# A change to a kernel

A Trainium2 kernel in Tile. Each change is traced through the code before it is run; then its result is given, and at the end why.

## The inputs

From the reference program:

~~~python
D_MODEL = 1024
BATCH = 1
SEQ = 256
DEPTH = 2
D_MIX = D_MODEL
D_RG = D_MIX // 2
RG_BLOCKS = 8
RG_BLOCK_W = D_RG // RG_BLOCKS
CONV_W = 4
RG_C = 8.0
GLA_HEADS = 4
GLA_VD = D_MIX - D_RG
GLA_KD = GLA_VD // 2
GLA_DK = GLA_KD // GLA_HEADS
GLA_DV = GLA_VD // GLA_HEADS
GLA_RANK = 16
GLA_TAU = 16.0
GLA_CHUNK = 64
D_IN = 2 * D_RG + 2 * GLA_KD + 2 * GLA_VD + GLA_RANK
D_FF = 2816
N_EXPERTS = 8
TOP_K = 2
N_DENSE = (DEPTH + 1) // 2
N_MOE = DEPTH // 2
EPS = 1e-6
kernel_name = "hybrid_rglru_gla_moe_adaln_trunk"
_drawn_inputs = setup_inputs
def setup_inputs(seed: int = 0) -> dict:
    key = jax.random.key(seed)
    ks = jax.random.split(key, 32)
    def nrm(k, shape, scale):
        return scale * jax.random.normal(k, shape, jnp.float32)
    a0 = jax.random.uniform(ks[13], (DEPTH, D_RG), jnp.float32, 0.9, 0.999)
    a_root = a0 ** (1.0 / RG_C)
    rg_lambda = jnp.log(a_root) - jnp.log1p(-a_root)
    return {
        "x": nrm(ks[0], (BATCH, SEQ, D_MODEL), 1.0),
        "c": nrm(ks[1], (BATCH, D_MODEL), 1.0),
        "ada_w": nrm(ks[2], (DEPTH, D_MODEL, 6 * D_MODEL), 0.5 * D_MODEL ** -0.5),
        "ada_b": nrm(ks[3], (DEPTH, 6 * D_MODEL), 0.01),
        "norm_mix_g": 1.0 + nrm(ks[4], (DEPTH, D_MODEL), 0.05),
        "norm_ffn_g": 1.0 + nrm(ks[5], (DEPTH, D_MODEL), 0.05),
        "w_in": nrm(ks[6], (DEPTH, D_MODEL, D_IN), D_MODEL ** -0.5),
        "rg_conv_w": nrm(ks[7], (DEPTH, CONV_W, D_RG), CONV_W ** -0.5),
        "rg_conv_b": nrm(ks[8], (DEPTH, D_RG), 0.01),
        "rg_wa": nrm(ks[9], (DEPTH, RG_BLOCKS, RG_BLOCK_W, RG_BLOCK_W), RG_BLOCK_W ** -0.5),
        "rg_ba": nrm(ks[10], (DEPTH, D_RG), 0.01),
        "rg_wx": nrm(ks[11], (DEPTH, RG_BLOCKS, RG_BLOCK_W, RG_BLOCK_W), RG_BLOCK_W ** -0.5),
        "rg_bx": nrm(ks[12], (DEPTH, D_RG), 0.01),
        "rg_lambda": rg_lambda,
        "gla_wg2": nrm(ks[14], (DEPTH, GLA_RANK, GLA_KD), GLA_RANK ** -0.5),
        "gla_bg": nrm(ks[15], (DEPTH, GLA_KD), 0.1),
        "gla_norm_g": 1.0 + nrm(ks[16], (DEPTH, GLA_DV), 0.05),
        "w_out": nrm(ks[17], (DEPTH, D_MIX, D_MODEL), D_MIX ** -0.5),
        "ffn_w1": nrm(ks[18], (N_DENSE, D_MODEL, D_FF), D_MODEL ** -0.5),
        "ffn_w3": nrm(ks[19], (N_DENSE, D_MODEL, D_FF), D_MODEL ** -0.5),
        "ffn_w2": nrm(ks[20], (N_DENSE, D_FF, D_MODEL), D_FF ** -0.5),
        "router_w": nrm(ks[21], (N_MOE, D_MODEL, N_EXPERTS), D_MODEL ** -0.5),
        "moe_w1": nrm(ks[22], (N_MOE, N_EXPERTS, D_MODEL, D_FF), D_MODEL ** -0.5),
        "moe_w3": nrm(ks[23], (N_MOE, N_EXPERTS, D_MODEL, D_FF), D_MODEL ** -0.5),
        "moe_w2": nrm(ks[24], (N_MOE, N_EXPERTS, D_FF, D_MODEL), D_FF ** -0.5),
        "final_g": 1.0 + nrm(ks[25], (D_MODEL,), 0.05),
    }
def setup_inputs(seed=0):
    import zlib
    import numpy as np
    out = dict(_drawn_inputs(seed))
    spreads = {}
    factors = {'rg_conv_b': 4.403, 'rg_ba': 64.0, 'rg_bx': 44.518, 'gla_bg': 3.915, 'gla_norm_g': 3.926}
    for name, (base, spread) in spreads.items():
        noise = np.random.default_rng([zlib.crc32(name.encode()), seed]).standard_normal(out[name].shape)
        drawn = base * np.exp(spread * noise) if base else spread * noise
        out[name] = __import__('jax').numpy.asarray(drawn.astype(out[name].dtype))
    for name, factor in factors.items():
        out[name] = (out[name] * factor).astype(out[name].dtype)
    return out
~~~

## The kernel

This version passes the check below. Parts that the changes do not touch are left out, as marked.

~~~python
from contextlib import ExitStack
import concourse.bass as bass
import concourse.tile as tile
from concourse import mybir
from concourse._compat import with_exitstack
from concourse.masks import make_identity
F32 = mybir.dt.float32
F32R = mybir.dt.float32r
BF16 = mybir.dt.bfloat16
I32 = mybir.dt.int32
AF = mybir.ActivationFunctionType
ALU = mybir.AluOpType
AX = mybir.AxisListType
PSUM = bass.MemoryType.PSUM
P = 128
SEQ, D, DEPTH = 256, 1024, 2
NT = SEQ // P
KD = D // P
DFF = 2816
KF = DFF // P
NE = 8
EPS = 1e-6
TAU = 16.0
RAW_BUFS = 6
SPLIT_BUFS = 5
HOLD = 5
_COLS = {}
def _plan_cols():
    off = 0
    for name, n in (
        ("nmg", 16), ("nfg", 16), ("cT", 8), ("convw", 32), ("convb", 8), ("ba", 8),
        ("bx", 8), ("lam", 8), ("bg", 4), ("glag", 2), ("rw", 64),
    ):
        _COLS[name] = (off, n)
        off += n
    return off
NCOLS = _plan_cols()
@with_exitstack
# ... lines 39 to 59 left out
):
    nc = tc.nc
    pe, dve, act, pool = nc.tensor, nc.vector, nc.scalar, nc.gpsimd
    cst = ctx.enter_context(tc.tile_pool(name="cst", bufs=1))
    wk = ctx.enter_context(tc.tile_pool(name="wk", bufs=2))
    rawp = ctx.enter_context(tc.tile_pool(name="rawp", bufs=RAW_BUFS))
    splp = ctx.enter_context(tc.tile_pool(name="splp", bufs=SPLIT_BUFS))
    front = ctx.enter_context(ExitStack())
    pre = front.enter_context(tc.tile_pool(name="pre", bufs=1))
    psa = ctx.enter_context(tc.tile_pool(name="psa", bufs=4, space=PSUM))
    psb = ctx.enter_context(tc.tile_pool(name="psb", bufs=2, space=PSUM))
    psm = ctx.enter_context(tc.tile_pool(name="psm", bufs=2, space=PSUM))
    uid = [0]
    def nm(s):
        uid[0] += 1
        return f"{s}{uid[0]}"
    def pa():
        return psa.tile([P, 512], F32, tag="a", name=nm("pa"))
    def pb():
        return psb.tile([P, 512], F32, tag="b", name=nm("pb"))
    def pm():
        return psm.tile([P, 512], F32, tag="m", name=nm("pm"))
    def const(shape, dt, name, pl=cst):
        return pl.tile(shape, dt, tag=name, name=name)
    def load(ap):
        t = rawp.tile([P, 2048], F32, tag="raw", name=nm("raw"))
        nc.sync.dma_start(t[:], ap)
        return t
    def split(src, n=1024):
        hi = splp.tile([P, 1024], F32R, tag="whi", name=nm("whi"))
        lo = splp.tile([P, 1024], F32R, tag="wlo", name=nm("wlo"))
        with ExitStack() as order:
            if held["n"] > 0:
                held["n"] -= 1
                for i in held["behind"]:
                    order.enter_context(tc.issue_after(i.ins))
            act.activation(hi[:, :n], src, AF.Copy)
            dve.tensor_tensor(lo[:, :n], src, hi[:, :n].bitcast(F32), op=ALU.subtract)
        return hi, lo
    held = {"n": 0, "behind": []}
    def hold(n, *behind):
        held.update(n=n, behind=list(behind))
    def mm3(ps, l_hi, l_lo, r_hi, r_lo, first, last):
        pe.matmul(ps, l_hi, r_hi, start=first, stop=False)
        pe.matmul(ps, l_hi, r_lo, start=False, stop=False)
        pe.matmul(ps, l_lo, r_hi, start=False, stop=last)
    cv = const([P, NCOLS], F32, "cv")
    act.dma_start(cv[:], cols)
    xs = const([P, NT, D], F32, "xs")
    def col(name, i, n=1):
        o = _COLS[name][0] + i
        return cv[:, o:o + n]
    ident = const([P, P], F32, "ident")
# ... lines 113 to 129 left out
    act.activation(e_[:], lam, AF.Abs)
    act.activation(e_[:], e_[:], AF.Exp, scale=-1.0)
    dve.tensor_scalar(s_[:], e_[:], 2.0, None, op0=ALU.add)
    dve.reciprocal(s_[:], s_[:])
# ... lines 134 to 145 left out
    pool.memset(ones[:], 1.0)
    keep = const([P, SEQ], F32, "keep", pre)
    pool.memset(keep[:], 1.0)
    pool.memset(keep[:].rearrange("p (c i) -> p c i", i=64)[:, :, 0:1], 0.0)
# ... lines 150 to 156 left out
    def transpose(o, i):
        pe.transpose(o, i, ident[:i.shape[0], :i.shape[0]])
    gate_m = const([P, D], F32, "gate_m", pre)
    gate_f = const([P, D], F32, "gate_f")
    mod = {}
    def ada_group(layer, g, on_dve=False):
        bias = pre.tile([P, 512], F32, tag="abias", name=nm("abias"), bufs=2)
        for j in range(4):
            o = g * 2048 + j * 512
            act.dma_start(bias[32 * j:32 * j + 32, :],
                          ada_b[layer:layer + 1, o:o + 512].to_broadcast([32, 512]))
        if on_dve:
            acc = cst.tile([P, 2048], F32, tag="xn", name=nm("aacc"))
        else:
            ps = pb()
        for k in range(KD):
            w = load(ada_w[layer, k * P:(k + 1) * P, g * 2048:(g + 1) * 2048])
            if on_dve:
                if k == 0:
                    dve.tensor_scalar(acc[:], w[:], cs[:, 0:1], None, op0=ALU.mult)
                else:
                    dve.scalar_tensor_tensor(acc[:], w[:], cs[:, k:k + 1], acc[:], op0=ALU.mult, op1=ALU.add)
            else:
                for j in range(4):
                    pe.matmul(ps[32 * j:32 * j + 32, :], cact[:, k, :], w[:, j * 512:(j + 1) * 512],
                              start=(k == 0), stop=(k == KD - 1))
            if k < KD - 1:
                yield
        if on_dve:
            ps = pm()
            for j in range(4):
                pe.matmul(ps[32 * j:32 * j + 32, :], ones[:, 0:32], acc[:, j * 512:(j + 1) * 512],
                          start=True, stop=True)
        row = wk.tile([P, 512], F32, tag="arow", name=nm("arow"))
        dve.tensor_tensor(row[:], ps[:], bias[:], op=ALU.add)
        kinds = (("sh_m", "sc_m"), ("gt_m", "sh_f"), ("sc_f", "gt_f"))[g]
        if any(kd[:2] != "gt" for kd in kinds):
            tp = pm()
            tv = tp[:].rearrange("p (b j) -> p b j", b=4)
            for b in range(4):
                transpose(tv[:, b, :], row[:, b * P:(b + 1) * P])
            for v, kd in enumerate(kinds):
                if kd[:2] == "gt":
                    continue
                m = cst.tile([P, KD], F32, tag=f"{kd}{layer}", name=f"{kd}{layer}")
                for jj in range(2):
                    c0 = 32 * (2 * v + jj)
                    dve.tensor_copy(m[:, 4 * jj:4 * jj + 4].unsqueeze(2), tv[:, :, c0:c0 + 1])
                if kd[:2] == "sc":
                    gn = col("nmg" if kd == "sc_m" else "nfg", 8 * layer, 8)
                    dve.scalar_tensor_tensor(m[:], m[:], 1.0, gn, op0=ALU.add, op1=ALU.mult)
                mod[kd, layer] = m
        for v, kd in enumerate(kinds):
            if kd[:2] == "gt":
                rows[kd, layer] = (row, 64 * v)
        yield
    rows = {}
    def spread(kind, layer, use):
        row, c0 = rows[kind, layer]
        for jj in range(2):
            bp = pm()
            pe.matmul(bp[:], ident[:, c0 + 32 * jj:c0 + 32 * jj + 1].to_broadcast([P, P]), row[:],
                      start=True, stop=True)
            use(slice(jj * 512, (jj + 1) * 512), bp[:])
    def gate(kind, layer, dst):
        spread(kind, layer, lambda s, v: act.activation(dst[:, s], v, AF.Copy))
    queue = []
    def fill(n):
        while n > 0 and queue:
            if next(queue[0], "end") == "end":
                queue.pop(0)
            else:
                n -= 1
    def rest():
        fill(1000)
    def rms(t):
        ss = wk.tile([P, 2], F32, tag=f"ss{t}", name=nm("ss"))
        for c in range(2):
            s = slice(c * 512, (c + 1) * 512)
            junk = wk.tile([P, 512], F32, tag="s", name=nm("junk"))
            sq = act.activation(junk[:], xs[:, t, s], AF.Square, accum_out=ss[:, c:c + 1])
        rs = wk.tile([P, 1], F32, tag=f"rs{t}", name=nm("rs"))
        dve.tensor_scalar(rs[:], ss[:, 0:1], ss[:, 1:2], D * EPS, op0=ALU.add, op1=ALU.add)
        pool.tensor_tensor(rs[:], rs[:], mhalf[:, 0:1], op=ALU.pow)
        return rs, sq
    def norm():
        dg = []
        for t in range(NT):
            rs, sq = rms(t)
            dg.append(pre.tile([P, P], F32, tag=f"dg{t}", name=nm("dg")))
            dd = dve.tensor_scalar(dg[t][:], ident[:], rs[:], 32.0, op0=ALU.mult, op1=ALU.mult)
        hold(HOLD, sq, dd)
        return dg
    def modulated(dg, a, b, use):
        for k in range(0, KD, 2):
            tp = pm()
            tv = tp[:].rearrange("p (k t) -> p k t", k=2)
            for kk in range(2):
                for t in range(NT):
                    pe.matmul(tv[:, kk, t * P:(t + 1) * P], xs[:, t, (k + kk) * P:(k + kk + 1) * P], dg[t][:],
                              start=True, stop=True)
            h = pre.tile([P, 2, SEQ], F32, tag="h32", name=nm("h32"), bufs=2)
            for kk in range(2):
                act.activation(h[:, kk, :], tv[:, kk, :], AF.Identity,
                               bias=b[:, k + kk:k + kk + 1], scale=a[:, k + kk:k + kk + 1])
            use(k, h)
    def hi_lo_into(hi, lo):
        def use(k, h):
            dve.tensor_copy(hi[:, k:k + 2, :], h[:])
            dve.tensor_tensor(lo[:, k:k + 2, :], h[:], hi[:, k:k + 2, :].bitcast(F32), op=ALU.subtract)
        return use
    def wide(tag):
        return cst.tile([P, KD, SEQ], F32R, tag=tag, name=nm(tag))
    def load_fill(ap, n):
        t = load(ap)
        fill(n)
        return t
    def stationary_pair(ps, unit, h_hi, h_lo):
        parts = [split(unit[:, 0:1024]), split(unit[:, 1024:2048])]
        pv = ps.rearrange("p (b t) -> p b t", b=2)
        for b in range(2):
            for k in range(KD):
                hi, lo = parts[k // 4]
                o = (k % 4) * 256 + b * P
                wh, wl = hi[:, o:o + P], lo[:, o:o + P]
                pe.matmul(pv[:, b, :], wh, h_hi[:, k, :], start=(k == 0), stop=False)
                pe.matmul(pv[:, b, :], wh, h_lo[:, k, :], start=False, stop=False)
                pe.matmul(pv[:, b, :], wl, h_hi[:, k, :], start=False, stop=(k == KD - 1))
        return pv
    def residual(units, l_hi, l_lo, gate, n_fill=0):
        acc = [[pb(), pb()], [pa(), pa()]]
        n = 2 * len(units)
        def add(k0, parts, t, c):
            for i, (hi, lo) in enumerate(parts):
                k = k0 + i
                mm3(acc[t][c][:], l_hi[:, k, t * P:(t + 1) * P], l_lo[:, k, t * P:(t + 1) * P],
                    hi[:, c * 512:(c + 1) * 512], lo[:, c * 512:(c + 1) * 512], k == 0, k == n - 1)
        def parts_of(u):
            w = load(units[u])
            if u % 2 == 0:
                fill(n_fill)
            return [split(w[:, i * 1024:(i + 1) * 1024]) for i in range(2)]
        for u in range(len(units) - 2):
            for i, p in enumerate(parts_of(u)):
                for t in range(NT):
                    for c in range(2):
                        add(2 * u + i, [p], t, c)
        parts = parts_of(len(units) - 2) + parts_of(len(units) - 1)
        for t in range(NT):
            for c in range(2):
                add(n - 4, parts, t, c)
                s = slice(c * 512, (c + 1) * 512)
                y = pre.tile([P, 512], F32, tag="y", name=nm("y"), bufs=2)
                dve.tensor_tensor(y[:], acc[t][c][:], gate[:, s], op=ALU.mult)
                dve.tensor_tensor(xs[:, t, s], xs[:, t, s], y[:], op=ALU.add)
    def mixer(layer, per_unit, before_out):
        dg = norm()
        h_hi, h_lo = wide("wide_hi"), wide("wide_lo")
        modulated(dg, mod["sc_m", layer], mod["sh_m", layer], hi_lo_into(h_hi, h_lo))
        with tc.tile_pool(name=f"mix{layer}", bufs=1) as mp:
            def mt(shape, name, dt=F32):
                return mp.tile(shape, dt, tag=name, name=f"{name}{layer}")
            bda, bdx = mt([P, 4, P], "bda"), mt([P, 4, P], "bdx")
            for bd, w in ((bda, wa), (bdx, wx)):
                pool.memset(bd[:], 0.0)
                for p in range(2):
                    act.dma_start(bd[64 * p:64 * p + 64, :, 64 * p:64 * p + 64],
                                  w[layer, p::2].rearrange("g d e -> d g e"))
            wg = mt([16, 256], "wg")
            act.dma_start(wg[:], wg2[layer])
            fw = mt([P, P], "fl")
            act.dma_start(fw[:], winf[layer])
            fp = mt([P, 2, P], "gg", F32R)
            fhi, flo = fp[:, 0, :], fp[:, 1, :]
            act.activation(fhi, fw[:], AF.Copy)
            dve.tensor_tensor(flo, fw[:], fhi.bitcast(F32), op=ALU.subtract)
            ps = pa()
            for k in range(KD):
                mm3(ps[:16, :SEQ], fhi[:, 16 * k:16 * k + 16], flo[:, 16 * k:16 * k + 16],
                    h_hi[:, k, :], h_lo[:, k, :], k == 0, k == KD - 1)
            fl = mt([16, SEQ], "fl")
            act.activation(fl[:], ps[:16, :SEQ], AF.Copy)
            ps = pa()
            pv = ps[:].rearrange("p (b t) -> p b t", b=2)
            for b in range(2):
                pe.matmul(pv[:, b, :], wg[:, b * P:(b + 1) * P], fl[:], start=True, stop=True)
            ya, lf, cum = mt([P, 2, SEQ], "ya"), mt([P, 2, SEQ], "lf"), mt([P, 2, SEQ], "cum")
            for b in range(2):
                bgc = col("bg", 2 * layer + b)
                act.activation(ya[:, b, :], pv[:, b, :], AF.Abs, bias=bgc)
                dve.tensor_scalar(lf[:, b, :], pv[:, b, :], bgc, 0.0, op0=ALU.add, op1=ALU.min)
            act.activation(ya[:], ya[:], AF.Exp, scale=-1.0)
            act.activation(ya[:], ya[:], AF.Ln, bias=one[:])
            dve.tensor_tensor(lf[:], lf[:], ya[:], op=ALU.subtract)
            for b in range(2):
                dve.tensor_tensor_scan(cum[:, b, :], keep[:], lf[:, b, :], 0.0, op0=ALU.mult, op1=ALU.add)
            def chunks(t):
                return t[:].rearrange("p b (c i) -> p (b c) i", i=64)
            e1, e2, e3, e4 = (mt([P, 2, SEQ], f"e{i}") for i in range(4))
            cc = chunks(cum)
            dve.tensor_tensor(chunks(ya), cc, cc[:, :, 31:32].to_broadcast([P, 8, 64]), op=ALU.subtract)
            dve.tensor_tensor(chunks(lf), cc, cc[:, :, 63:64].to_broadcast([P, 8, 64]), op=ALU.subtract)
            act.activation(e1[:], ya[:], AF.Exp, scale=1.0 / TAU)
# ... lines 360 to 430 left out
            for g in range(4):
                dve.tensor_tensor_scan(i_[:, g, :], r_[:, g, :], u[:, g, :], 0.0, op0=ALU.mult, op1=ALU.add)
            def natural(u0, dst, func):
                ps = [pa(), pa()]
                for i in range(2):
# ... lines 436 to 447 left out
            vg = cst.tile([P, NT, D], F32, tag="xn", name=nm("vg"))
# ... lines 449 to 473 left out
            for h in range(2):
                r = slice(64 * h, 64 * h + 64)
                for t in range(NT):
                    for b in range(2):
                        for c in (2 * t, 2 * t + 1):
                            pe.matmul(ov[h][64 * (c % 2):64 * (c % 2) + 64, t, b, :],
                                      qint[r, b, c * 64:(c + 1) * 64], sta[r, c, b, :],
                                      start=True, stop=False)
                        pe.matmul(ov[h][:, t, b, :], st[:, h, 2 * b + t, :],
                                  v[:, t, (2 * b + h) * P:(2 * b + h + 1) * P], start=False, stop=True)
            on = mt([P, NT, 4, P], "on")
            onp = on[:].rearrange("p t (b h) e -> p h t b e", h=2)
# ... lines 486 to 490 left out
            dve.tensor_scalar(ss[:], ss[:], 1.0 / P, EPS, op0=ALU.mult, op1=ALU.add)
            rs = mt([P, 8], "ors")
            pool.tensor_tensor(rs[:], ss[:], mhalf[:], op=ALU.pow)
            rsv = rs[:].rearrange("p (h t b) -> p h t b", h=2, t=2)
            for h in range(2):
                for t in range(NT):
                    dve.tensor_tensor(onp[:, h, t], ov[h][:, t],
                                      rsv[:, h, t].unsqueeze(2).to_broadcast([P, 2, P]), op=ALU.mult)
            natural(8, gl, AF.Silu)
            onf = on[:].rearrange("p t h e -> p t (h e)")
            dve.tensor_tensor(onf, onf, gl, op=ALU.mult)
            m_hi, m_lo = wide("wide_hi"), wide("wide_lo")
            dve.tensor_tensor(gg[:], gg[:], i_[:], op=ALU.mult)
            act.activation(m_hi[:, 0:4, :], gg[:], AF.Copy)
            dve.tensor_tensor(m_lo[:, 0:4, :], gg[:], m_hi[:, 0:4, :].bitcast(F32), op=ALU.subtract)
            gcol = col("glag", layer)
            for b in range(2):
                tp = pm()
                tv = tp[:].rearrange("p (h t) -> p h t", h=2)
                for h in range(2):
                    for t in range(NT):
                        transpose(tv[:, h, t * P:(t + 1) * P], on[:, t, 2 * b + h, :])
                o = slice(4 + 2 * b, 6 + 2 * b)
                act.activation(m_hi[:, o, :], tv, AF.Copy, scale=gcol)
                dve.scalar_tensor_tensor(m_lo[:, o, :], tv, gcol, m_hi[:, o, :].bitcast(F32),
                                         op0=ALU.mult, op1=ALU.subtract)
            rest()
            gate("gt_m", layer, gate_m)
            before_out()
            residual([wout[layer, i] for i in range(4)], m_hi, m_lo, gate_m)
    def dense(layer, per_unit):
        dg = norm()
        h_hi, h_lo = wide("wide_hi"), wide("wide_lo")
        modulated(dg, mod["sc_f", layer], mod["sh_f", layer], hi_lo_into(h_hi, h_lo))
        gate("gt_f", layer, gate_f)
        fill(8)
        with tc.tile_pool(name="ffn", bufs=1) as fp:
            a_hi = fp.tile([P, KF, SEQ], F32R, tag="a_hi", name="a_hi")
            a_lo = fp.tile([P, KF, SEQ], F32R, tag="a_lo", name="a_lo")
            for u in range(11):
                p1, p3 = pa(), pa()
                stationary_pair(p1[:], load(f1[u]), h_hi, h_lo)
                s = wk.tile([P, 512], F32, tag="s", name=nm("s"))
                act.activation(s[:], p1[:], AF.Silu)
                stationary_pair(p3[:], load_fill(f3[u], per_unit), h_hi, h_lo)
                dve.tensor_tensor(s[:], s[:], p3[:], op=ALU.mult)
                o = slice(2 * u, 2 * u + 2)
                sv = s[:].rearrange("p (b t) -> p b t", b=2)
                act.activation(a_hi[:, o, :], sv, AF.Copy)
                dve.tensor_tensor(a_lo[:, o, :], sv, a_hi[:, o, :].bitcast(F32), op=ALU.subtract)
            residual([f2[i] for i in range(11)], a_hi, a_lo, gate_f, n_fill=1)
        rest()
    ready = {}
    def router_set():
        layer = DEPTH - 1
        A, B = mod["sc_f", layer], mod["sh_f", layer]
        ab = cst.tile([P, NT, D], F32, tag="xn", name="ab")
        for i, (m, scale) in enumerate(((A, 32.0), (B, 1.0))):
            for q in range(2):
                bp = pm()
                for kk in range(4):
                    k = 4 * q + kk
                    pe.matmul(bp[:, kk * P:(kk + 1) * P], m[:, k:k + 1].to_broadcast([P, P]), ident[:],
                              start=True, stop=True)
                act.activation(ab[:, i, q * 512:(q + 1) * 512], bp[:], AF.Copy, scale=scale)
        gate("gt_f", layer, gate_f)
        rw = col("rw", 0, 64).rearrange("p (k e) -> p k e", k=KD)
        rwa = const([P, KD, NE], F32, "rwa")
        dve.tensor_tensor(rwa[:], rw, A[:].unsqueeze(2).to_broadcast([P, KD, NE]), op=ALU.mult)
        lb_ps = pm()
        for k in range(KD):
            pe.matmul(lb_ps[:, :NE], B[:, k:k + 1].to_broadcast([P, P]), rw[:, k, :],
                      start=(k == 0), stop=(k == KD - 1))
        lb = const([P, NE], F32, "lb")
        dve.tensor_copy(lb[:], lb_ps[:, :NE])
        ready.update(a=ab[:, 0, :], b=ab[:, 1, :], rwa=rwa, lb=lb)
    def experts():
        a_b, b_b, rwa, lb = ready["a"], ready["b"], ready["rwa"], ready["lb"]
        front.close()
        ep = ctx.enter_context(tc.tile_pool(name="moe", bufs=1, reuse_waits="tile"))
        def et(shape, name, dt=F32, bufs=1):
            return ep.tile(shape, dt, tag=name, name=nm(name), bufs=bufs)
        l = et([P, NT, NE], "l")
        y = et([P, NT, D], "y")
        t_hi = et([P, NT, D], "t_hi", F32R)
        t_lo = et([P, NT, D], "t_lo", F32R)
        xT = cst.tile([P, KD, SEQ], F32, tag="wide_hi", name=nm("xT"))
        for t in range(NT):
            for q in range(2):
                tp = pm()
                tv = tp[:].rearrange("p (k s) -> p k s", k=4)
                for kk in range(4):
                    k = 4 * q + kk
                    transpose(tv[:, kk, :], xs[:, t, k * P:(k + 1) * P])
                o = xT[:, 4 * q:4 * q + 4, t * P:(t + 1) * P]
                act.activation(o, tv, AF.Copy)
            rs, sq = rms(t)
            lg = pa()
            for k in range(KD):
                pe.matmul(lg[:, :NE], xT[:, k, t * P:(t + 1) * P], rwa[:, k, :],
                          start=(k == 0), stop=(k == KD - 1))
            dve.tensor_scalar(l[:, t, :], lg[:, :NE], rs[:], 32.0, op0=ALU.mult, op1=ALU.mult)
            dve.tensor_tensor(l[:, t, :], l[:, t, :], lb[:], op=ALU.add)
            dve.scalar_tensor_tensor(y[:, t, :], xs[:, t, :], rs[:], a_b, op0=ALU.mult, op1=ALU.mult)
            dve.tensor_tensor(y[:, t, :], y[:, t, :], b_b, op=ALU.add)
            act.activation(t_hi[:, t, :], y[:, t, :], AF.Copy)
            dve.tensor_tensor(t_lo[:, t, :], y[:, t, :], t_hi[:, t, :].bitcast(F32), op=ALU.subtract)
        tri8 = et([P, NE, NE], "tri8")
        pool.memset(tri8[:], 1.0)
        pool.affine_select(tri8[:], tri8[:], pattern=[[1, NE], [-1, NE]], compare_op=ALU.is_gt, fill=0.0,
                           base=0, channel_multiplier=0)
        gt_, eq_ = et([P, NT, NE, NE], "gt_"), et([P, NT, NE, NE], "eq_")
        le = l[:].unsqueeze(3).to_broadcast([P, NT, NE, NE])
        lj = l[:].unsqueeze(2).to_broadcast([P, NT, NE, NE])
        dve.tensor_tensor(eq_[:], lj, le, op=ALU.is_equal)
        dve.tensor_tensor(eq_[:], eq_[:], tri8[:].unsqueeze(1).to_broadcast([P, NT, NE, NE]), op=ALU.mult)
        dve.tensor_tensor(gt_[:], lj, le, op=ALU.is_gt)
        dve.tensor_tensor(gt_[:], gt_[:], eq_[:], op=ALU.add)
        rank = et([P, NT, NE], "rank")
        dve.tensor_reduce(rank[:], gt_[:], axis=AX.X, op=ALU.add)
        sel = et([P, NT, NE], "sel")
        dve.tensor_scalar(sel[:], rank[:], 2.0, None, op0=ALU.is_lt)
        selb = et([P, NT, NE], "selb", BF16)
        dve.tensor_copy(selb[:], sel[:])
        mx = et([P, NT], "mx")
        dve.tensor_reduce(mx[:], l[:], axis=AX.X, op=ALU.max)
        gates = et([P, NT, NE], "gates")
        dve.tensor_tensor(gates[:], l[:], mx[:].unsqueeze(2).to_broadcast([P, NT, NE]), op=ALU.subtract)
        act.activation(gates[:], gates[:], AF.Exp)
        dve.tensor_tensor(gates[:], gates[:], sel[:], op=ALU.mult)
        den = et([P, NT], "den")
        dve.tensor_reduce(den[:], gates[:], axis=AX.X, op=ALU.add)
        dve.reciprocal(den[:], den[:])
        dve.tensor_tensor(gates[:], gates[:], den[:].unsqueeze(2).to_broadcast([P, NT, NE]), op=ALU.mult)
        tri, oneb = et([P, P], "tri", BF16), et([P, P], "oneb", BF16)
        pool.memset(tri[:], 1.0)
        pool.affine_select(tri[:], tri[:], pattern=[[1, P]], compare_op=ALU.is_gt, fill=0.0,
                           base=0, channel_multiplier=-1)
        pool.memset(oneb[:], 1.0)
        pp = pm()
        pv = pp[:, :NT * NE].rearrange("p (t e) -> p t e", t=NT)
        pe.matmul(pv[:, 0, :], tri[:], selb[:, 0, :], start=True, stop=True)
        pe.matmul(pv[:, 1, :], oneb[:], selb[:, 0, :], start=True, stop=False)
        pe.matmul(pv[:, 1, :], tri[:], selb[:, 1, :], start=False, stop=True)
        pos = et([P, NT, NE], "pos")
        dve.scalar_tensor_tensor(pos[:], pv, 1.0, sel[:], op0=ALU.add, op1=ALU.mult)
        iota_i = et([P, P], "iota_i", I32)
        pool.iota(iota_i[:], pattern=[[1, P]], base=1, channel_multiplier=0)
        iota = et([P, P], "iota")
        dve.tensor_copy(iota[:], iota_i[:])
        def one_hot(oh, of, e):
            for t in range(NT):
                i = dve.tensor_scalar(oh[:, t, :], iota[:], of[:, t, e:e + 1], None, op0=ALU.is_equal)
            return i
        def turned(oh, dt):
            tp = pm()
            tv = tp[:, :SEQ].rearrange("p (t s) -> p t s", t=NT)
            for t in range(NT):
                transpose(tv[:, t, :], oh[:, t, :].bitcast(F32))
            o = et([P, NT, P], "oht", dt, bufs=3)
            act.activation(o[:], tv, AF.Copy)
            return o
        xe = {}
        def prepare(e):
            oh = et([P, NT, 2, P], "oh", F32R)
            for i in range(2):
                oi = one_hot(oh[:, :, i, :], pos, e + i)
            if e == 0:
                hold(HOLD, oi)
            x_hi, x_lo = wide("wide_hi"), wide("wide_lo")
            for k in range(0, KD, 2):
                for src, dst in ((t_hi, x_hi), (t_lo, x_lo)):
                    gp = pm()
                    gv = gp[:].rearrange("p (k s) -> p k s", k=2)
                    for kk in range(2):
                        for t in range(NT):
                            pe.matmul(gv[:, kk, :], src[:, t, (k + kk) * P:(k + kk + 1) * P],
                                      oh[:, t].rearrange("p i s -> p (i s)"), start=(t == 0), stop=(t == NT - 1))
                    if dst is x_lo:
                        dve.tensor_copy(dst[:, k:k + 2, :], gv)
                    else:
                        act.activation(dst[:, k:k + 2, :], gv, AF.Copy)
            for i in range(2):
                xe[e + i] = (x_hi[:, :, i * P:(i + 1) * P], x_lo[:, :, i * P:(i + 1) * P],
                             turned(oh[:, :, i, :], F32R))
        a_hi = et([P, KF, P], "a_hi", F32R)
        a_lo = et([P, KF, P], "a_lo", F32R)
        def turn(c, a):
            n = 4 if c < 5 else 2
            tp = pm()
            tv = tp[:].rearrange("p (b s) -> p b s", b=4)
            for b in range(n):
                transpose(tv[:, b, :], a[:, b * P:(b + 1) * P])
            o = slice(4 * c, 4 * c + n)
            act.activation(a_hi[:, o, :], tv[:, :n, :], AF.Copy)
            dve.tensor_tensor(a_lo[:, o, :], tv[:, :n, :], a_hi[:, o, :].bitcast(F32), op=ALU.subtract)
        def inner(e, c):
            x_hi, x_lo, _ = xe[e]
            p1, p3 = pa(), pa()
            if c < 5:
                n = 512
                for h in range(2):
                    for ps, w_ in ((p1, m1), (p3, m3)):
                        w = load(w_[e, 2 * c + h])
                        for j in range(2):
                            hi, lo = split(w[:, j * 1024:(j + 1) * 1024])
                            for kk in range(2):
                                k = 4 * h + 2 * j + kk
                                mm3(ps[:], x_hi[:, k, :], x_lo[:, k, :], hi[:, kk * 512:(kk + 1) * 512],
                                    lo[:, kk * 512:(kk + 1) * 512], k == 0, k == KD - 1)
            else:
                n = 256
                for ps, w_ in ((p1, m1), (p3, m3)):
                    w = load(w_[e, 10])
                    for j in range(2):
                        hi, lo = split(w[:, j * 1024:(j + 1) * 1024])
                        for kk in range(4):
                            k = 4 * j + kk
                            mm3(ps[:, :n], x_hi[:, k, :], x_lo[:, k, :], hi[:, kk * n:(kk + 1) * n],
                                lo[:, kk * n:(kk + 1) * n], k == 0, k == KD - 1)
            a = wk.tile([P, 512], F32, tag="s", name=nm("s"))
            act.activation(a[:, :n], p1[:, :n], AF.Silu)
# ... lines 713 to 716 left out
            def add(k, part, c):
                s = slice(c * 512, (c + 1) * 512)
                mm3(acc[c][:], a_hi[:, k, :], a_lo[:, k, :], part[0][:, s], part[1][:, s], k == 0, k == KF - 1)
# ... lines 720 to 731 left out
        def scatter(e, acc):
            oht = xe[e][2]
            ob = cst.tile([P, NT, D], F32R, tag="xn", name=nm("ob"))
            for c in range(2):
# ... lines 736 to 740 left out
                else:
                    o = wk.tile([P, 512], F32, tag="s", name=nm("o"))
# ... lines 743 to 757 left out
        for e in range(NE):
            last = None
            for c in range(6):
                a = inner(e, c)
                if c == 0 and done is not None:
                    scatter(*done)
                if last is not None:
                    turn(c - 1, last)
                last = a
                if c == 2 and e == 0:
                    pos2 = et([P, NT, NE], "pos2")
                    dve.tensor_scalar(pos2[:], pos[:], -float(P), None, op0=ALU.add)
                    cnt_ps = pm()
                    for t in range(NT):
                        pe.matmul(cnt_ps[:, :NE], oneb[:], selb[:, t, :], start=(t == 0), stop=(t == NT - 1))
                    cnt = et([P, 1], "cnt")
                    dve.tensor_reduce(cnt[:], cnt_ps[:, :NE], axis=AX.X, op=ALU.max)
                    dve.tensor_scalar(cnt[:], cnt[:], float(P), None, op0=ALU.is_gt)
                    over = et([P, 1], "over", I32)
                    dve.tensor_copy(over[:], cnt[:])
                if c == 2 and e == NE - 1:
                    for t in range(NT):
                        dve.tensor_tensor(y[:, t, :], y[:, t, :], gate_f[:], op=ALU.mult)
                        dve.tensor_tensor(xs[:, t, :], xs[:, t, :], y[:, t, :], op=ALU.add)
                    fgt = et([P, D], "y")
                    act.dma_start(fgt[:], fg.to_broadcast([P, D]))
                    act.activation(fgt[:], fgt[:], AF.Copy, scale=32.0)
            turn(5, last)
            if e % 2 == 1 and e + 1 < NE:
# ... lines 787 to 790 left out
        with tc.If(flag > 0):
            for e in range(NE):
                oh = et([P, NT, P], "oh")
                one_hot(oh, pos2, e)
                h = cst.tile([P, KD, P], F32, tag="wide_hi", name=nm("xo"))
                for q in range(2):
                    gp = pm()
                    gv = gp[:].rearrange("p (k s) -> p k s", k=4)
                    for kk in range(4):
                        k = 4 * q + kk
                        for i, src in enumerate((t_hi, t_lo)):
                            for t in range(NT):
                                pe.matmul(gv[:, kk, :], src[:, t, k * P:(k + 1) * P].bitcast(F32), oh[:, t, :],
                                          start=(i + t == 0), stop=(i + t == NT))
                    act.activation(h[:, 4 * q:4 * q + 4, :], gv, AF.Copy)
                oht = turned(oh, F32)
                aT = et([P, KF, P], "a_hi")
                for c in range(6):
                    n = 512 if c < 5 else 256
                    nk = 4 if c < 5 else 8
                    p1, p3 = pa(), pa()
                    for hh in range(KD // nk):
                        for ps, w_ in ((p1, m1), (p3, m3)):
                            w = load(w_[e, 2 * c + hh])
                            for kk in range(nk):
                                k = nk * hh + kk
                                pe.matmul(ps[:, :n], h[:, k, :], w[:, kk * n:(kk + 1) * n],
                                          start=(k == 0), stop=(k == KD - 1))
                    a = wk.tile([P, 512], F32, tag="s", name=nm("s"))
                    act.activation(a[:, :n], p1[:, :n], AF.Silu)
                    dve.tensor_tensor(a[:, :n], a[:, :n], p3[:, :n], op=ALU.mult)
                    nb = n // P
                    tp = pm()
                    tv = tp[:].rearrange("p (b s) -> p b s", b=4)
                    for b in range(nb):
                        transpose(tv[:, b, :], a[:, b * P:(b + 1) * P])
                    act.activation(aT[:, 4 * c:4 * c + nb, :], tv[:, :nb, :], AF.Copy)
                acc = [pb(), pb()]
                for u in range(11):
                    w = load(m2[e, u])
# ... lines 831 to 835 left out
                for c in range(2):
                    s = slice(c * 512, (c + 1) * 512)
                    o = wk.tile([P, 512], F32, tag="s", name=nm("oo"))
                    dve.tensor_tensor(o[:], acc[c][:], gate_f[:, s], op=ALU.mult)
                    for t in range(NT):
                        sp = pm()
                        pe.matmul(sp[:], oht[:, t, :], o[:], start=True, stop=True)
                        dve.scalar_tensor_tensor(xs[:, t, s], sp[:], gates[:, t, e:e + 1], xs[:, t, s],
                                                 op0=ALU.mult, op1=ALU.add)
        o = et([P, NT, D], "t_lo")
        for t in range(NT):
            rs, _ = rms(t)
            dve.scalar_tensor_tensor(o[:, t, :], xs[:, t, :], rs[:], fgt[:], op0=ALU.mult, op1=ALU.mult)
            nc.sync.dma_start(out[t * P:(t + 1) * P, :], o[:, t, :])
    first = ada_group(0, 0)
    for _ in range(5):
        next(first)
    nc.sync.dma_start(xs[:], x.rearrange("(b p) d -> p b d", p=P))
    for _ in first:
        pass
    queue += [ada_group(0, 1), ada_group(0, 2)]
    mixer(0, 2, lambda: None)
    queue += [ada_group(1, 0), ada_group(1, 1, True), ada_group(1, 2, True)]
    dense(0, 1)
    mixer(1, 0, router_set)
    experts()
def _layouts(np, a):
    f = np.ascontiguousarray
    def cols8(v):
        v = v.reshape(-1, P)
        return v.T
    def k_units(w, cols):
        w = w.reshape(KD, P, -1, 256)
        return w.transpose(2, 1, 0, 3).reshape(-1, P, 2048)
    def half_units(w):
        w = w.reshape(2, 4, P, -1, 512)
        return w.transpose(3, 0, 2, 1, 4).reshape(-1, P, 2048)
    def row_units(w):
        return w.reshape(-1, 2, P, 1024).transpose(0, 2, 1, 3).reshape(-1, P, 2048)
# ... lines 875 to 880 left out
    def win_units(w):
        return np.concatenate([
            k_units(w[:, 1280:1536], 256),
            k_units(w[:, 1024:1280], 256),
            k_units(w[:, 0:512], 512),
            half_units(w[:, 1536:2048]),
            k_units(w[:, 512:1024], 512),
            half_units(w[:, 2048:2560]),
        ])
    def moe_units(w):
        return np.concatenate([half_units(w[:, :2560]), k_units(w[:, 2560:], 256)])
    return {
        "x": f(a["x"].reshape(SEQ, D)),
        "cols": f(cols),
        "ada_w": f(a["ada_w"]),
        "ada_b": f(a["ada_b"]),
        "win": np.stack([win_units(w) for w in a["w_in"]]),
        "winf": f(a["w_in"][:, :, 2560:].reshape(DEPTH, KD, P, 16).transpose(0, 2, 1, 3).reshape(DEPTH, P, P)),
        "wa": f(a["rg_wa"]),
        "wx": f(a["rg_wx"]),
# ... lines 901 to 910 left out
def kernel(**inputs):
# ... lines 912 to 919 left out
    for name, a in laid.items():
        arrays[f"in_{name}_dram"] = a
        args.append(nc.dram_tensor(f"in_{name}_dram", a.shape, _mybir.dt.from_np(a.dtype), kind="ExternalInput").ap())
    args.append(nc.dram_tensor("out_0_dram", (SEQ, D), F32, kind="ExternalOutput").ap())
# ... lines 924 to 928 left out
~~~

## The check

Each version is built for the chip and then run in the instruction-level simulator with its race detector on. The run must end, and the outputs must be finite and agree with the reference within bounds. A version can fail by a data race, a semaphore race, a deadlock, NaN or inf, wrong values, a read of memory that it has not written, or a refusal by the build. The simulator fills memory that was never written with NaN and refuses most reads of bytes that still belong to an earlier tile. Tile gives a tile its slot at its first write; tiles of one tag take their slots in the order in which the code first writes them, while other ready work may be reordered; a deadlock over slots is found when the kernel is built. The race detector takes semaphore waits and drains, with what follows from them, as order. Queue order serves between TensorE's matmuls and transposes, except in the row-tile case below; on another engine it does not order a compute instruction's write after an earlier compute instruction's read, whatever the distance. It also counts as data races, when nothing orders them, two engines on one PSUM bank and 32-partition quadrant, reads included; two matmuls from different row tiles of one tiling mode into one bank and quadrant; and two Pool instructions in which different Q7 cores both read or both write the same 16 partitions, the cores being counted from each operand's start partition. A wait on an engine's compute instruction covers its earlier compute instructions. Most reads of SBUF or PSUM bytes last written under another tensor's name are refused, padding included.

## Change 1, to the kernel above

~~~diff
--- before.py
+++ after.py
@@ -23,7 +23,8 @@
 TAU = 16.0
 RAW_BUFS = 6
 SPLIT_BUFS = 5
-HOLD = 5
+HOLD_N = 0
+HOLD_E = 4
 _COLS = {}
 def _plan_cols():
     off = 0
@@ -245,7 +246,7 @@
             rs, sq = rms(t)
             dg.append(pre.tile([P, P], F32, tag=f"dg{t}", name=nm("dg")))
             dd = dve.tensor_scalar(dg[t][:], ident[:], rs[:], 32.0, op0=ALU.mult, op1=ALU.mult)
-        hold(HOLD, sq, dd)
+        hold(HOLD_N, sq, dd)
         return dg
     def modulated(dg, a, b, use):
         for k in range(0, KD, 2):
@@ -309,10 +310,11 @@
                 y = pre.tile([P, 512], F32, tag="y", name=nm("y"), bufs=2)
                 dve.tensor_tensor(y[:], acc[t][c][:], gate[:, s], op=ALU.mult)
                 dve.tensor_tensor(xs[:, t, s], xs[:, t, s], y[:], op=ALU.add)
-    def mixer(layer, per_unit, before_out):
+    def mixer(layer, per_unit, after_norm):
         dg = norm()
         h_hi, h_lo = wide("wide_hi"), wide("wide_lo")
         modulated(dg, mod["sc_m", layer], mod["sh_m", layer], hi_lo_into(h_hi, h_lo))
+        after_norm()
         with tc.tile_pool(name=f"mix{layer}", bufs=1) as mp:
             def mt(shape, name, dt=F32):
                 return mp.tile(shape, dt, tag=name, name=f"{name}{layer}")
@@ -516,7 +518,6 @@
                                          op0=ALU.mult, op1=ALU.subtract)
             rest()
             gate("gt_m", layer, gate_m)
-            before_out()
             residual([wout[layer, i] for i in range(4)], m_hi, m_lo, gate_m)
     def dense(layer, per_unit):
         dg = norm()
@@ -539,20 +540,11 @@
                 act.activation(a_hi[:, o, :], sv, AF.Copy)
                 dve.tensor_tensor(a_lo[:, o, :], sv, a_hi[:, o, :].bitcast(F32), op=ALU.subtract)
             residual([f2[i] for i in range(11)], a_hi, a_lo, gate_f, n_fill=1)
-        rest()
+            rest()
     ready = {}
     def router_set():
         layer = DEPTH - 1
         A, B = mod["sc_f", layer], mod["sh_f", layer]
-        ab = cst.tile([P, NT, D], F32, tag="xn", name="ab")
-        for i, (m, scale) in enumerate(((A, 32.0), (B, 1.0))):
-            for q in range(2):
-                bp = pm()
-                for kk in range(4):
-                    k = 4 * q + kk
-                    pe.matmul(bp[:, kk * P:(kk + 1) * P], m[:, k:k + 1].to_broadcast([P, P]), ident[:],
-                              start=True, stop=True)
-                act.activation(ab[:, i, q * 512:(q + 1) * 512], bp[:], AF.Copy, scale=scale)
         gate("gt_f", layer, gate_f)
         rw = col("rw", 0, 64).rearrange("p (k e) -> p k e", k=KD)
         rwa = const([P, KD, NE], F32, "rwa")
@@ -563,9 +555,10 @@
                       start=(k == 0), stop=(k == KD - 1))
         lb = const([P, NE], F32, "lb")
         dve.tensor_copy(lb[:], lb_ps[:, :NE])
-        ready.update(a=ab[:, 0, :], b=ab[:, 1, :], rwa=rwa, lb=lb)
+        ready.update(rwa=rwa, lb=lb)
     def experts():
-        a_b, b_b, rwa, lb = ready["a"], ready["b"], ready["rwa"], ready["lb"]
+        A, B = mod["sc_f", DEPTH - 1], mod["sh_f", DEPTH - 1]
+        rwa, lb = ready["rwa"], ready["lb"]
         front.close()
         ep = ctx.enter_context(tc.tile_pool(name="moe", bufs=1, reuse_waits="tile"))
         def et(shape, name, dt=F32, bufs=1):
@@ -575,6 +568,7 @@
         t_hi = et([P, NT, D], "t_hi", F32R)
         t_lo = et([P, NT, D], "t_lo", F32R)
         xT = cst.tile([P, KD, SEQ], F32, tag="wide_hi", name=nm("xT"))
+        rss = []
         for t in range(NT):
             for q in range(2):
                 tp = pm()
@@ -591,10 +585,7 @@
                           start=(k == 0), stop=(k == KD - 1))
             dve.tensor_scalar(l[:, t, :], lg[:, :NE], rs[:], 32.0, op0=ALU.mult, op1=ALU.mult)
             dve.tensor_tensor(l[:, t, :], l[:, t, :], lb[:], op=ALU.add)
-            dve.scalar_tensor_tensor(y[:, t, :], xs[:, t, :], rs[:], a_b, op0=ALU.mult, op1=ALU.mult)
-            dve.tensor_tensor(y[:, t, :], y[:, t, :], b_b, op=ALU.add)
-            act.activation(t_hi[:, t, :], y[:, t, :], AF.Copy)
-            dve.tensor_tensor(t_lo[:, t, :], y[:, t, :], t_hi[:, t, :].bitcast(F32), op=ALU.subtract)
+            rss.append(rs)
         tri8 = et([P, NE, NE], "tri8")
         pool.memset(tri8[:], 1.0)
         pool.affine_select(tri8[:], tri8[:], pattern=[[1, NE], [-1, NE]], compare_op=ALU.is_gt, fill=0.0,
@@ -656,20 +647,28 @@
             for i in range(2):
                 oi = one_hot(oh[:, :, i, :], pos, e + i)
             if e == 0:
-                hold(HOLD, oi)
+                hold(HOLD_E, oi)
+            if e == 0:
+                for t in range(NT):
+                    dve.tensor_scalar(y[:, t, :], xs[:, t, :], rss[t][:], 32.0, op0=ALU.mult, op1=ALU.mult)
+                    act.activation(t_hi[:, t, :], y[:, t, :], AF.Copy)
+                    dve.tensor_tensor(t_lo[:, t, :], y[:, t, :], t_hi[:, t, :].bitcast(F32), op=ALU.subtract)
             x_hi, x_lo = wide("wide_hi"), wide("wide_lo")
             for k in range(0, KD, 2):
-                for src, dst in ((t_hi, x_hi), (t_lo, x_lo)):
-                    gp = pm()
-                    gv = gp[:].rearrange("p (k s) -> p k s", k=2)
-                    for kk in range(2):
+                gp = pm()
+                gv = gp[:].rearrange("p (k s) -> p k s", k=2)
+                for kk in range(2):
+                    for i, src in enumerate((t_hi, t_lo)):
                         for t in range(NT):
                             pe.matmul(gv[:, kk, :], src[:, t, (k + kk) * P:(k + kk + 1) * P],
-                                      oh[:, t].rearrange("p i s -> p (i s)"), start=(t == 0), stop=(t == NT - 1))
-                    if dst is x_lo:
-                        dve.tensor_copy(dst[:, k:k + 2, :], gv)
-                    else:
-                        act.activation(dst[:, k:k + 2, :], gv, AF.Copy)
+                                      oh[:, t].rearrange("p i s -> p (i s)"),
+                                      start=(i + t == 0), stop=(i + t == NT))
+                h = et([P, 2, SEQ], "h32", bufs=2)
+                for kk in range(2):
+                    act.activation(h[:, kk, :], gv[:, kk, :], AF.Identity,
+                                   bias=B[:, k + kk:k + kk + 1], scale=A[:, k + kk:k + kk + 1])
+                dve.tensor_copy(x_hi[:, k:k + 2, :], h[:])
+                dve.tensor_tensor(x_lo[:, k:k + 2, :], h[:], x_hi[:, k:k + 2, :].bitcast(F32), op=ALU.subtract)
             for i in range(2):
                 xe[e + i] = (x_hi[:, :, i * P:(i + 1) * P], x_lo[:, :, i * P:(i + 1) * P],
                              turned(oh[:, :, i, :], F32R))
@@ -802,7 +801,9 @@
                             for t in range(NT):
                                 pe.matmul(gv[:, kk, :], src[:, t, k * P:(k + 1) * P].bitcast(F32), oh[:, t, :],
                                           start=(i + t == 0), stop=(i + t == NT))
-                    act.activation(h[:, 4 * q:4 * q + 4, :], gv, AF.Copy)
+                    for kk in range(4):
+                        k = 4 * q + kk
+                        act.activation(h[:, k, :], gv[:, kk, :], AF.Identity, bias=B[:, k:k + 1], scale=A[:, k:k + 1])
                 oht = turned(oh, F32)
                 aT = et([P, KF, P], "a_hi")
                 for c in range(6):
@@ -855,7 +856,7 @@
         pass
     queue += [ada_group(0, 1), ada_group(0, 2)]
     mixer(0, 2, lambda: None)
-    queue += [ada_group(1, 0), ada_group(1, 1, True), ada_group(1, 2, True)]
+    queue += [ada_group(1, 0), ada_group(1, 1, True), ada_group(1, 2)]
     dense(0, 1)
     mixer(1, 0, router_set)
     experts()
~~~

### Trace

1. Inventory of the diff, in order.
   - `HOLD` becomes `HOLD_N = 0` and `HOLD_E = 4`; `norm()` arms no held splits.
   - `mixer` calls `after_norm()` (`router_set`) just after `modulated`, instead of before `residual`.
   - `dense`: `rest()` moves inside the `ffn` pool.
   - `router_set` loses `ab` (tag "xn") and its `pm` banks; `experts` takes `A`, `B` from `mod` instead.
   - The `t` loop collects `rss`; `y`, `t_hi`, `t_lo` are written in `prepare(0)`, without modulation.
   - `prepare` sums both halves into one `pm` bank, then uses `A`, `B` into new tag "h32" ([P, 2, 256], bufs 2), then makes `x_hi`, `x_lo`.
   - The overflow branch applies `A`, `B` per `k`.
   - `ada_group(1, 2, True)` becomes `ada_group(1, 2)`: its accumulator moves from SBUF tag "xn" to a `pb()` bank.

2. Holds. With `n=0`, `held["n"] > 0` is false, so `split` adds no edges. These are only ordering edges; data dependences stay with Tile. For `prepare(0)`, four splits wait behind `oi`, which is written before them. No cycle arises, since `oi` reads `iota` and `pos` only.

3. Modulation algebra. Formerly the token was x·rs·32·A + B, gathered by the one-hot. Now x·rs·32 is gathered and then gets `scale=A`, `bias=B`. Could an empty slot differ? It now holds B instead of 0. `turned(oh)` has a zero column for such a slot, so the finite result scatters as zero if the scatter uses `oht` as its operand; `scatter` is partly left out. In `gv`, `start=(i + t == 0)` and `stop=(i + t == NT)`: (0,0) starts, (1,1) gives 2 = NT and stops. Two `kk` groups share a bank on different columns, each finished before the next; the second start clears bits, not data, as the Trainium skill's PSUM page states. Values close.

4. New names. `A` and `B` have tags "sc_f1" and "sh_f1" in `cst`, which stays open, so `front.close()` does not take them. `rss[t]` uses tags "rs0" and "rs1" with two slots; the next printed `rms` calls are at the end. "h32" is written in both `kk` halves before `dve.tensor_copy` reads it. Per-partition fp32 bias and scale operands are legal on ScalarE. The added 4 KiB in "moe" cannot be checked in total, because other allocations are left out.

5. `router_set` moved. It needs `mod["sc_f", 1]`, `mod["sh_f", 1]` and `rows["gt_f", 1]`. All are made by the queue, which `rest()` empties in `dense` before `mixer(1, ...)`. `gate_f` is rewritten after `dense`'s residual has read it, as a tracked WAR. This closes.

6. The changed ada group. The question is how long its `pb()` bank lives beside `residual`'s `acc = [[pb(), pb()], [pa(), pa()]]`, when `psb` has `bufs=2`. Each group takes eight steps: k = 0 to 6 yield seven times, and the eighth call does k = 7, the row and the final yield.
   - `fill(8)` in `dense` completes ada_group(1, 0).
   - Units u = 0..7 with `load_fill(f3[u], 1)` run all eight steps of ada_group(1, 1, True).
   - Units u = 8, 9, 10 run ada_group(1, 2) at k = 0, 1, 2. Its `ps` gets a "b" slot at k = 0.
   - `residual` fills on even `u`: u = 0 does k = 3, u = 2 k = 4, u = 4 k = 5, u = 6 k = 6, u = 8 k = 7 plus `row`.

7. The "b" slots. First writes in code order: `ps` (k = 0), then acc[0][0] and acc[0][1], both at residual u = 0. `ps` has slot 0, acc[0][0] slot 1. acc[0][0] lives to the end of `residual`, so acc[0][1] needs slot 0. That is released only after `dve.tensor_tensor(row[:], ps[:], bias[:], op=ALU.add)`, which needs k = 7, written at residual u = 8. So the u = 0 matmuls into acc[0][1] must wait for work written much later. Can reordering get that work done first? It depends on the "raw" and split slots.

8. Split slots. `SPLIT_BUFS = 5`. Every split half is read by an acc[0][1] matmul (t = 0, c = 1), so none is released while acc[0][1] has no slot. u = 0 takes two, u = 1 takes two, the first half of u = 2 takes the fifth. The second half of u = 2 gets no `whi`, so the raw tile of `f2[2]` stays held, since its second half is still to be read. The raw tiles of `f2[3]` and later stay unsplit.

9. Raw slots. `RAW_BUFS = 6`. Code order of first writes, as `load(units[u])` precedes `fill(n_fill)`:
   f2[0], ada k3, f2[1], f2[2], ada k4, f2[3], f2[4], ada k5, f2[5], f2[6], ada k6, f2[7], f2[8], ada k7.
   f2[0] and f2[1] are fully split and freed. The ada tiles k3 to k6 are freed by their matmuls into `ps`, which already owns its slot and can run ahead of the blocked matmuls. Held: f2[2], f2[3], f2[4], f2[5], f2[6], five slots. ada k6 passes through the sixth and leaves. f2[7] then takes it: six held. f2[8] finds no slot, and ada k7 comes after f2[8] in the same tag, so it cannot go first.

10. The cycle: ada k7 waits for f2[8]'s slot; that waits for f2[2]'s raw release; that waits for a split slot; that waits for the matmul into acc[0][1]; that waits for `ps`; `ps` waits for ada k7. Even the most generous reordering stops here, because same-tag first writes keep code order. Did earlier tiles leave spare slots? Raw tiles of f1 and f3 are released by their splits and split tiles by their matmuls, so all 6 and 5 are available, as counted. `pa()` for acc[1][*] has four slots and does not help.

11. The former version: ada_group(1, 2, True) kept its accumulator in SBUF tag "xn" and took only a `pm()` bank at the end, so both "b" slots were free for `residual`. ada_group(1, 0) had finished with its bank within `fill(8)`. That is the protection the edit removes.

12. The `rest()` move has nothing left to pump: the queue empties at u = 10 of `residual`. The overflow branch's per-`k` activations write all of `h` before its readers.

13. Weighing: the slot cycle is certain on any schedule, arises in `dense`, and is found while the kernel is built. The expert changes follow later in the program and look sound in the printed lines. The forecast is a deadlock over slots.

Verdict before the run: it deadlocks (chance of passing: 4 in 100).

### Result

The version deadlocked.

~~~text
DeadlockException: Deadlock detected!
Tile whi379_2958 (needed by I-2960, InstActivation from kernel.py::97) is waiting for a slot of tag 'whi' of pool 'splp' (bufs=5); all of that tag's slots are held by whi366_2880, whi368_2884, whi371_2914, whi373_2918, whi377_2954.
Tile pb361_2869 (needed by I-2891, InstMatmult from kernel.py::104) is waiting for a slot of tag 'b' of pool 'psb' (bufs=2); all of that tag's slots are held by pb326_2544, pb360_2868.
Tile raw408_3168 (needed by I-3169, InstDMACopy from kernel.py::87) is waiting for a slot of tag 'raw' of pool 'rawp' (bufs=6); all of that tag's slots are held by raw375_2946, raw381_2986, raw386_3020, raw392_3060, raw397_3094, raw403_3134.
If the tiles on a line above must be live at the same time, raise bufs= for their tag or give some of them another tag.
  line 925, in kernel: with _tile.TileContext(nc, schedule_with_timeline_sim=True) as tc:
~~~

## Trying a fix

Steps 7 to 10 found it: `pb326` is the ada `ps`, `pb360` and `pb361` are acc[0][0] and acc[0][1], `whi379` is `f2[2]`'s second half, `raw408` is `f2[8]`. `row` must precede `residual`, as `rest()` already ensures in `mixer`; this keeps the PSUM accumulator.

~~~diff
--- before.py
+++ after.py
@@ -540,6 +540,6 @@
                 act.activation(a_hi[:, o, :], sv, AF.Copy)
                 dve.tensor_tensor(a_lo[:, o, :], sv, a_hi[:, o, :].bitcast(F32), op=ALU.subtract)
+            rest()
             residual([f2[i] for i in range(11)], a_hi, a_lo, gate_f, n_fill=1)
-            rest()
     ready = {}
     def router_set():
~~~

The loads k = 3 to 7 now precede `f2[0]`, their matmuls free the raw slots, and `row` frees the bank, so `residual` gets both "b" slots; its fills find an empty queue. Two "arow" slots still hold the two gate rows. No tile is added. The risk is a hidden later fault in the lines of `experts`, some of which are left out. These look sound where printed. Chance of passing: 84 in 100.

The patched version passed the check.

The pass confirms that running `rest()` before `residual` cures the fault and that the expert changes hold for the inputs of the check. Whether that run entered the branch under `tc.If(flag > 0)`, and so its changed lines, is not shown. The patched version was not run on a chip. That `row` must precede `residual` is stricter than needed: by the count of step 9, loading k = 7 ahead of `f2[7]` would also have left it a raw slot, though no such version was run. The accumulator stays in a `pb()` bank, so the change is kept whole. Given up is pumping the last ada steps between the `f2` units; `n_fill=1` now finds an empty queue and could go.

## Why change 1 failed

The deciding rule is that tiles of one tag are first written in code order and keep their slot until released. An open accumulator therefore may not need a later tile of a tag that is stalled by tiles waiting for the slot which the accumulator holds. Before change 1, `ada_group(1, 2, True)` accumulated in SBUF tag "xn" and took PSUM only after its last weight, so both "b" slots were free for `residual`.

On a chip. The build stops while the instructions are being ordered, so no program exists and nothing reaches a chip.

The trace in hindsight. The forecast was right, and steps 6 to 10 decided it. At least two statements are false. Step 3: "`turned(oh)` has a zero column for such a slot"; `turned` transposes, so the slots lie on its partitions and an empty slot is a zero row there (the zero column is in `oh`). Step 11: "took only a `pm()` bank at the end"; for g = 2 the kinds include "sc_f", so `tp = pm()` follows `ps = pm()`, which makes two. The finding depends on neither. Step 5 also credits `rest()` with emptying the queue; in the version traced, the fills have already emptied it, as steps 6 and 12 count.

Step 3 rests on left-out lines of `scatter` for empty slots, and step 4 leaves the space total open. The patched version, which only moves `rest()`, passes and so settles both for the check. The trace names no second fault, and the run showed none.

To carry over. When a tile that is filled step by step, such as an accumulator in PSUM, moves into another tag, count that tag's slots over the whole stretch in which it stays open. Then check whether any step still to come needs a shared-tag tile that comes after tiles held up by the missing slot.
